# A change to a kernel

A Trainium2 kernel in raw Bass for eight cores. Each change is traced through the code before it is run; then its result is given, and at the end why.

## The inputs

From the reference program:

~~~python
D_MODEL = 1024
BATCH = 4
SEQ = 8192
DEPTH = 1
D_MIX = D_MODEL
D_POOL = D_MIX // 2
D_CONV = D_MIX - D_POOL
POOL_WINDOWS = (2, 4, 8, 16)
N_POOL_GROUPS = len(POOL_WINDOWS)
POOL_GROUP_W = D_POOL // N_POOL_GROUPS
CONV_WIDTH = 31
LN_EPS = 1e-5
DEEPNORM_ALPHA = (2.0 * DEPTH) ** 0.25
DEEPNORM_BETA = (8.0 * DEPTH) ** -0.25
IN_SPLITS = (D_POOL, D_POOL, 2 * D_CONV, D_CONV)
D_IN = sum(IN_SPLITS)
def setup_inputs(seed: int = 0) -> dict:
    key = jax.random.key(seed)
    ks = jax.random.split(key, 20)
    f32 = jnp.float32
    nrm = lambda k, shape, s: (jax.random.normal(k, shape, f32) * s)
    inputs = {
        "x": nrm(ks[0], (BATCH, SEQ, D_MODEL), 1.0),
        "c": nrm(ks[1], (BATCH, D_MODEL), 1.0),
        "w_ada": nrm(ks[2], (D_MODEL, 3 * D_MODEL), 0.5 * D_MODEL ** -0.5),
        "b_ada": nrm(ks[3], (3 * D_MODEL,), 0.01),
        "w_in": nrm(ks[4], (D_MODEL, D_IN), D_MODEL ** -0.5),
        "b_in": nrm(ks[5], (D_IN,), 0.01),
        "w_pool": nrm(ks[6], (N_POOL_GROUPS, POOL_GROUP_W, POOL_GROUP_W), DEEPNORM_BETA * POOL_GROUP_W ** -0.5),
        "b_pool": nrm(ks[7], (N_POOL_GROUPS, POOL_GROUP_W), 0.01),
        "ls_pool": 1.0 + nrm(ks[8], (D_POOL,), 0.02),
        "w_dw": nrm(ks[9], (CONV_WIDTH, 1, D_CONV), CONV_WIDTH ** -0.5),
        "b_dw": nrm(ks[10], (D_CONV,), 0.01),
        "ln_conv_g": 1.0 + nrm(ks[11], (D_CONV,), 0.02),
        "ln_conv_b": nrm(ks[12], (D_CONV,), 0.01),
        "w_pw": nrm(ks[13], (D_CONV, D_CONV), DEEPNORM_BETA * D_CONV ** -0.5),
        "b_pw": nrm(ks[14], (D_CONV,), 0.01),
        "w_out": nrm(ks[15], (D_MIX, D_MODEL), DEEPNORM_BETA * D_MIX ** -0.5),
        "b_out": nrm(ks[16], (D_MODEL,), 0.01),
        "ln_post_g": 1.0 + nrm(ks[17], (D_MODEL,), 0.02),
        "ln_post_b": nrm(ks[18], (D_MODEL,), 0.01),
    }
    return inputs
~~~

## The kernel

This version passes the check below. Parts that the changes do not touch are left out, as marked.

~~~python
import numpy as np
from contextlib import ExitStack
import concourse.bass as bass
import concourse.mybir as mybir
from concourse.bass_utils import run_bass_kernel_spmd
F32 = mybir.dt.float32
BF16 = mybir.dt.bfloat16
AF = mybir.ActivationFunctionType
ALU = mybir.AluOpType
AX = mybir.AxisListType
D = 1024
DIN = 2560
SEQ = 8192
NCORES = 8
TOK = 4096
TT = 512
NSUB = TT // 128
NT = TOK // TT
HL = 32
HU = 16
W = HU + TT
KW = 31
NPH = 8
NV = TT // NPH
# ... lines 25 to 31 left out
C_C, C_BIN, C_BPOOL, C_LS, C_LNG, C_LNB, C_BPW, C_MASK, C_INVC, C_BADA, C_BDW = (
    0, 8, 28, 32, 36, 40, 44, 48, 49, 113, 129)
NCOL = 129 + 32
SEMS = (
    "d_cols", "d_brow", "d_bout", "d_xin0", "d_xin1", "d_xin2", "d_xf0", "d_xf1",
    "d_l0", "d_l1", "d_l2", "d_l3", "d_stl0", "d_stl1", "d_stl2", "d_stl3",
    "d_f0", "d_f1", "d_f2", "d_f3", "d_st0", "d_st1", "d_st2", "d_st3",
    "d_wtab", "d_wa0", "d_wa1", "d_wa2", "d_wa3", "d_wa4", "d_wa5", "d_wa6", "d_wa7", "d_wg",
    "d_win0", "d_win1", "d_win2", "d_win3", "d_win4", "d_wpool", "d_wpw", "d_gpb", "d_wout",
# ... lines 41 to 49 stand in the diff
def pf_groups():
    order = [("mod", 0, 0)]
    for k in range(NT):
        b = k - 1
        order += [("sig", k, j) for j in range(4)]
        if k == 0:
            order += [("sigh", 0, j) for j in range(4)]
        order += [("a", k, j) for j in range(4)]
# ... lines 58 to 75 stand in the diff
            order += [("op", k, i) for i in range(8)]
    return order
def freed_by(key):
    kind, k, i = key
    if kind in ("u", "za", "sig", "zb"):
        return kind, 4 * k + i + 1
    if kind in ("uh", "sigh", "gate"):
        return kind, i + 1
    if kind == "ah":
# ... lines 85 to 98 left out
def build_nc():
    nc = bass.Bass("TRN2", target_bir_lowering=False)
    def din(name, shape):
        return nc.dram_tensor(name, shape, F32, kind="ExternalInput").ap()
    x = din("x", [HL + TOK, D])
    cols = din("cols", [128, NCOL])
    rows = din("rows", [2, 1024])
    wtab = din("wtab", [128, 32 * ND * NPH])
    gpb = din("gpb", [128, 2 * D])
    w_ada = din("w_ada", [D, 3 * D])
    w_in = din("w_in", [D, DIN])
    w_pool = din("w_pool", [4, 128, 128])
    w_pw = din("w_pw", [512, 512])
    w_out = din("w_out", [D, D])
    y = nc.dram_tensor("y", [TOK, D], F32, kind="ExternalOutput").ap()
    with ExitStack() as es:
# ... lines 115 to 118 left out
        S = {n: es.enter_context(nc.semaphore(n)) for n in SEMS}
        colt = sb("colt", [128, NCOL], F32)
        bprow = sb("bprow", [1, D], BF16)
        gpbt = sb("gpbt", [128, 2 * D], F32)
# ... lines 123 to 125 left out
        epst = sb("epst", [128, 1], F32)
# ... lines 127 to 133 left out
        wout = sb("wout", [128, 8, D], BF16)
        wpw = sb("wpw", [128, 4, 512], BF16)
        wpool = sb("wpool", [128, 4, 128], BF16)
# ... lines 137 to 142 left out
        xn = sb("xn", [128, NSUB, D], BF16)
# ... lines 144 to 150 left out
        rstd = sb("rstd", [128, NV], F32)
# ... lines 152 to 162 left out
        yb, ya, szb, sza, pooled, lnv, sig = [av(i) for i in range(7)]
# ... lines 164 to 170 left out
        csq = arena[:, 6, :].rearrange("p (g t) -> p g t", t=NV)
# ... lines 172 to 183 left out
        def col(c, n=1):
            return colt[:, c:c + n]
# ... lines 186 to 193 left out
        wg = fball[:].rearrange("p a b -> p (a b)").bitcast(BF16).rearrange("p (c n) -> p c n", n=D)
        gate = gpbt[:, 0:D]
        boutst = gpbt[0:1, D:2 * D]
# ... lines 197 to 204 left out
        def fslot(n):
            i = n - 4 * (NT - 1)
            if i < 0:
                r = n % NF
                return (fbuf[r], fst[r], fmv[r], fve[r], frs[r], fnm[r], "d_f%d" % r, 16 * (n // NF + 1),
                        "d_st%d" % r, n - NF if n >= NF else None)
            if i < 3:
                return xin[i][:], lst[i], lmv[i], lve[i], lrs[i], lnm[i], "d_l%d" % i, 16, "d_stl%d" % i, None
            return (ubuf[:].rearrange("p a b -> p (a b)")[:, 0:D], fst[3], fmv[3], fve[3], frs[3], fnm[3],
                    "d_l3", 16, "d_stl3", n - NF)
        def sp(e):
            def load_x(n):
                xt, _, _, _, _, _, sem, _, last = xslot(n)
                if last is not None:
                    e.wait_ge(S["xn"], last + 1)
# ... lines 220 to 224 left out
            def load_f(n):
                ft, _, _, _, _, _, sem, _, st, _ = fslot(n)
                i = n - 4 * (NT - 1)
                if i == 3:
                    e.wait_ge(S["pooled"], 4 * NT)
                elif i >= 0:
                    e.wait_ge(S["xn"], 4 * NT + 1)
                elif n >= NF:
                    e.wait_ge(S[st], 16 * (n // NF))
                else:
                    e.wait_ge(S["gmod"], 2)
                r0 = HL + n * 128
                e.dma_start(out=ft, in_=x[r0:r0 + 128, :]).then_inc(S[sem], 16)
            def store(n):
                ft, _, _, _, _, _, _, _, st, _ = fslot(n)
# ... lines 240 to 248 stand in the diff
                    e.wait_ge(S["vh"], 4)
                else:
                    e.wait_ge(S["halov"], k)
                    e.wait_ge(S["cv"], 4 * k)
                for q in range(NPH):
                    e.dma_start(out=v8[NC16 * q:NC16 * (q + 1)].rearrange("p g j t -> p g (j t)"),
                                in_=vsrc[:, q].rearrange("p j t -> p (j t)")).then_inc(S["d_v8"], 16)
            def to_channels(k):
                e.wait_ge(S["cnorm"], k + 1)
                for q in range(NPH):
                    e.dma_start(out=cnb[:, q].rearrange("p j t -> p (j t)"),
                                in_=cbf[NC16 * q:NC16 * (q + 1)].rearrange("p (g j) t -> p g (j t)", j=4)
                                ).then_inc(S["d_cn"], 16)
# ... lines 262 to 272 stand in the diff
                to_phases(k)
                if k + 1 < NT:
                    load_x(nx + 3)
                if b >= 1:
# ... lines 277 to 280 left out
                        load_f(4 * b + s)
                if k + 2 < NT:
                    for s in range(3):
                        load_x(nx + 4 + s)
# ... lines 285 to 290 stand in the diff
                if b >= 0:
                    store(4 * b)
                    store(4 * b + 1)
# ... lines 294 to 305 stand in the diff
                if n >= NB:
                    sem, count = freed_by(groups[n - NB])
                    e.wait_ge(S[sem], count)
                return pF[n % NB]
            def transposes(k, q):
                if q == 0:
                    e.wait_ge(S["xn"], 5 + 4 * k)
                    if k == 0:
                        e.wait_ge(S["hth"], 8)
                    if k == 1:
                        e.wait_ge(S["htr"], 8)
                if q >= 2:
                    if k == 0:
                        e.wait_ge(S["htr"], 2 * (q - 1))
                    else:
                        e.wait_ge(S["ht"], 8 * (k - 1) + 2 * (q - 1))
                for c in (2 * q, 2 * q + 1):
                    for s in range(NSUB):
                        ins = e.transpose(
                            out=pT[q % 2][:, (c % 2) * 512 + s * 128:(c % 2) * 512 + (s + 1) * 128],
                            in_=xn[:, s, c * 128:(c + 1) * 128], identity=ident[:])
                ins.then_inc(S["tr"], 1)
            def in_proj(kind, k, i, m):
                if k == 0:
                    e.wait_ge(S["htm"], 8)
                    e.wait_ge(S["d_win%d" % (m // 4)], 16)
                else:
                    e.wait_ge(S["ht"], 8 * k)
                bk = take(kind, k, i)
                for kc in range(8):
                    ins = e.matmul(bk[:], lhsT=win[:, kc, m * 128:(m + 1) * 128], rhs=hT[:, kc, :],
                                   start=(kc == 0), stop=(kc == 7))
                ins.then_inc(S["ip"], 1)
            def in_proj_halo(kind, i, m):
# ... lines 340 to 342 left out
                for kc in range(8):
                    ins = e.matmul(bk[:, 0:HL], lhsT=win[:, kc, m * 128:(m + 1) * 128], rhs=hTh[:, kc, :],
                                   start=(kc == 0), stop=(kc == 7))
                ins.then_inc(S["iph"], 1)
            def conv(k, i):
                if i == 0:
                    e.wait_ge(S["d_v8"], 128 * (k + 1))
                if k == 0:
                    e.wait_ge(S["wconv"], 2 * i + 2)
                bk = take("cv", k, i)
                for g in range(8):
                    gr = 8 * i + g
                    for d in range(ND):
                        ins = e.matmul(bk[:, g * NV:(g + 1) * NV], lhsT=wconv[:, gr, d, :],
                                       rhs=v8[:, gr // 4, gr % 4, NH - d:NH - d + NV],
                                       start=(d == 0), stop=(d == ND - 1))
                ins.then_inc(S["cv"], 1)
            def stats(k):
                e.wait_ge(S["cvo"], 4 * k + 4)
                bk = take("st", k, 0)
                for gr in range(32):
                    e.matmul(bk[:, 0:NV], lhsT=blk[:], rhs=cbf[:, gr, :], start=(gr == 0), stop=(gr == 31))
                e.wait_ge(S["csq"], 4 * k + 4)
                for gr in range(32):
                    ins = e.matmul(bk[:, NV:2 * NV], lhsT=blk[:], rhs=csq[:, gr, :],
                                   start=(gr == 0), stop=(gr == 31))
                ins.then_inc(S["st"], 1)
# ... lines 370 to 402 left out
            for c in range(8):
                ins = e.transpose(out=pT[0][:, c * HL:(c + 1) * HL], in_=xnh[:, c * 128:(c + 1) * 128],
# ... lines 405 to 412 left out
            for kc in range(8):
                e.wait_ge(S["d_wa%d" % kc], 16)
                for j in range(16):
                    ins = e.matmul(bk[:, j:j + 1], lhsT=wa[kc][:, j * 128:(j + 1) * 128],
                                   rhs=siluc16[:, kc:kc + 1], start=False, stop=(kc == 7 and j == 15))
            ins.then_inc(S["mod"], 1)
            for k in range(NT):
# ... lines 420 to 432 left out
                if k == 1:
                    e.wait_ge(S["rep"], 8)
                    e.wait_ge(S["d_wg"], 16)
                    for h in range(2):
                        bk = take("gate", 0, h)
                        for kc in range(8):
                            ins = e.matmul(bk[:], lhsT=rep[:, kc, :], rhs=wg[:, kc, h * 512:(h + 1) * 512],
                                           start=(kc == 0), stop=(kc == 7))
                        ins.then_inc(S["gmod"], 1)
                if k > 0:
                    pointwise(b)
                    for g in range(4):
# ... lines 445 to 461 stand in the diff
                    in_proj("za", k, j, 4 + j)
# ... lines 463 to 469 stand in the diff
                    out_proj(b, 1)
                    transposes(k + 1, 2)
                    transposes(k + 1, 3)
# ... lines 473 to 484 left out
        def act(e):
            def norm_x(n):
                xt, _, _, _, rs, nm, _, _, _ = xslot(n)
                np_ = HL if n == 0 else 128
                dst = xnh if n == 0 else xn[:, (n - 1) % 4, :]
                if n > 4:
                    e.wait_ge(S["tr"], 4 * ((n - 1) // 4))
                e.wait_ge(S["l_nm"], n + 1)
                e.activation(out=dst, in_=xt[0:np_, :], func=AF.Identity, bias=nm[0:np_, :],
                             scale=rs[0:np_, :]).then_inc(S["xn"], 1)
            def std_x(n):
                _, _, mv, ve_, _, _, _, _, _ = xslot(n)
                np_ = HL if n == 0 else 128
                e.wait_ge(S["l_mv"], n + 1)
                e.activation(out=ve_[0:np_, :], in_=mv[0:np_, 1:2], func=AF.Sqrt, bias=epst[0:np_, :],
                             scale=1.0).then_inc(S["l_ve"], 1)
            def h_out(k, c):
                e.wait_ge(S["tr"], 4 * k + c // 2 + 1)
                if c == 0:
                    e.wait_ge(S["ip"], 20 * k)
                e.activation(out=hT[:, c, :], in_=pT[(c // 2) % 2][:, (c % 2) * 512:(c % 2 + 1) * 512],
                             func=AF.Identity, bias=modcol[:, c:c + 1],
                             scale=modcol[:, 8 + c:9 + c]).then_inc(S["ht"], 1)
            def sig_out(k, j):
# ... lines 509 to 511 left out
                e.activation(out=sig[:, j, :], in_=bank("sig", k, j)[:], func=AF.Sigmoid, bias=col(C_BIN + 12 + j),
                             scale=1.0).then_inc(S["sig"], 1)
            def u_out(k, j):
# ... lines 515 to 517 left out
                e.activation(out=ubuf[:, j, HU:W], in_=bank("u", k, j)[:], func=AF.Identity, bias=col(C_BIN + j),
                             scale=1.0).then_inc(S["u"], 1)
            def square(k, i):
                e.wait_ge(S["cvo"], 4 * k + i + 1)
                e.activation(out=csq[:, 8 * i:8 * i + 8, :], in_=cbf[:, 8 * i:8 * i + 8, :],
                             func=AF.Square).then_inc(S["csq"], 1)
            def za_out(k, j):
                e.wait_ge(S["ip"], 20 * k + 12 + j + 1)
                if k > 0:
                    e.wait_ge(S["ya"], 4 * (k - 1) + j + 1)
                e.activation(out=sza[:, j, :], in_=bank("za", k, j)[:], func=AF.Silu, bias=col(C_BIN + 4 + j),
                             scale=1.0).then_inc(S["za"], 1)
            def zb_out(k, j):
                e.wait_ge(S["ip"], 20 * k + 16 + j + 1)
                if k > 0:
                    e.wait_ge(S["yb"], 4 * (k - 1) + j + 1)
                e.activation(out=szb[:, j, :], in_=bank("zb", k, j)[:], func=AF.Silu, bias=col(C_BIN + 16 + j),
                             scale=1.0).then_inc(S["zb"], 1)
            def std_c(k):
                e.wait_ge(S["var"], k + 1)
                e.activation(out=ve[:], in_=ve[:], func=AF.Sqrt, bias=epst[:], scale=1.0).then_inc(S["std"], 1)
            def lnv_out(k, j):
                e.wait_ge(S["d_cn"], 128 * (k + 1))
                e.activation(out=lnv[:, j, :].rearrange("p (q t) -> p q t", q=NPH), in_=cnb[:, :, j, :],
                             func=AF.Silu, bias=col(C_LNB + j),
                             scale=col(C_LNG + j)).then_inc(S["lnv"], 1)
            def final(n):
# ... lines 545 to 550 stand in the diff
            e.wait_ge(S["init"], 4)
            std_x(0)
            norm_x(0)
            std_x(1)
# ... lines 555 to 569 left out
            for k in range(NT):
                b = k - 1
                nx = 1 + 4 * (k + 1)
                more = k + 1 < NT
                sig_out(k, 0)
                sig_out(k, 1)
                if b >= 1:
                    final(4 * (b - 1) + 2)
                sig_out(k, 2)
                sig_out(k, 3)
                if k == 0:
                    for j in range(4):
                        e.wait_ge(S["iph"], j + 1)
                        e.activation(out=hsig[:, j, :], in_=bank("sigh", 0, j)[:, 0:HL], func=AF.Sigmoid,
# ... lines 584 to 590 stand in the diff
                    e.wait_ge(S["bmask"], 1)
                    for m in range(4):
# ... lines 593 to 618 stand in the diff
                za_out(k, 1)
                if more:
                    norm_x(nx + 3)
                za_out(k, 2)
                za_out(k, 3)
                zb_out(k, 0)
                std_c(k)
                for j in range(1, 4):
                    zb_out(k, j)
                if more:
# ... lines 629 to 632 left out
                    for c in range(4, 8):
                        h_out(k + 1, c)
                    for j in range(4):
                        lnv_out(k, j)
                else:
                    for j in range(4):
                        lnv_out(k, j)
                    final(4 * b)
                if b >= 0:
                    final(4 * b + 1)
# ... lines 643 to 650 stand in the diff
                count[0] += 1
                ins.then_inc(S["dchain"], 1)
            def chained():
                e.wait_ge(S["dchain"], count[0])
            def stats_x(n):
                xt, st, mv, _, _, _, sem, cnt, last = xslot(n)
                np_ = HL if n == 0 else 128
                e.wait_ge(S[sem], cnt)
                e.bn_stats(out=st[0:np_, 0, :], in_=xt[0:np_, 0:512])
                chain(e.bn_stats(out=st[0:np_, 1, :], in_=xt[0:np_, 512:1024]))
                if last is not None:
                    e.wait_ge(S["xn"], last + 1)
                chained()
                e.bn_aggr(out=mv[0:np_, :], in_=st[0:np_].rearrange("p a b -> p (a b)")).then_inc(S["l_mv"], 1)
            def nm_x(n):
                _, _, mv, ve_, rs, nm, _, _, _ = xslot(n)
                np_ = HL if n == 0 else 128
                if n < 5:
                    e.wait_ge(S["l_ve"], n + 1)
                    chain(e.reciprocal(out=rs[0:np_, :], in_=ve_[0:np_, :]))
                    chained()
                else:
                    e.wait_ge(S["l_rs"], n - 4)
                e.wait_ge(S["l_mv"], n + 1)
                e.scalar_tensor_tensor(out=nm[0:np_, :], in0=mv[0:np_, 0:1], scalar=-1.0,
                                       in1=rs[0:np_, :], op0=ALU.mult, op1=ALU.mult).then_inc(S["l_nm"], 1)
# ... lines 677 to 699 left out
                e.scalar_tensor_tensor(out=yak(k)[:, g, :], in0=bank("gl", k, g)[:], scalar=col(C_BPOOL + g),
                                       in1=sza[:, g, :], op0=ALU.add, op1=ALU.mult).then_inc(S["ya"], 1)
# ... lines 702 to 709 left out
            def pooled_out(k, g):
# ... lines 711 to 716 left out
                ins = e.scalar_tensor_tensor(out=pooled[:, g, :], in0=sums[:, HU:W], scalar=1.0 / w,
                                             in1=ubuf[:, g, HU:W], op0=ALU.mult, op1=ALU.subtract)
                if k == 0:
# ... lines 720 to 726 left out
                    ins = e.tensor_tensor(out=pooled[:, g, 0:16], in0=tmph[:, 0:16],
                                          in1=ubuf[:, g, HU:HU + 16], op=ALU.subtract)
                ins.then_inc(S["pooled"], 1)
            def conv_norm(k):
# ... lines 731 to 738 left out
                e.tensor_tensor(out=ve[:], in0=bk[:, NV:2 * NV], in1=ve[:], op=ALU.subtract).then_inc(S["var"], 1)
# ... lines 740 to 742 left out
                e.wait_ge(S["std"], k + 1)
                e.reciprocal(out=rstd[:], in_=ve[:]).then_inc(S["rstd"], 1)
                e.wait_ge(S["rstd"], k + 1)
                e.tensor_tensor(out=cbf[:], in0=cbf[:],
                                in1=rstd[:].unsqueeze(1).broadcast_to([128, 32, NV]),
                                op=ALU.mult).then_inc(S["cnorm"], 1)
            def residual(b, i):
                n, h = 4 * b + i // 2, i % 2
                ft, st, mv, _, _, _, sem, cnt, _, last = fslot(n)
                half = ft[:, h * 512:(h + 1) * 512]
                e.wait_ge(S["op"], 8 * b + i + 1)
                e.wait_ge(S[sem], cnt)
                e.scalar_tensor_tensor(out=half, in0=half, scalar=ALPHA, in1=bank("op", b, i)[:],
                                       op0=ALU.mult, op1=ALU.add).then_inc(S["opev"], 1)
                e.wait_ge(S["opev"], 8 * b + i + 1)
                ins = e.bn_stats(out=st[:, h, :], in_=half)
                if h == 1:
                    chain(ins)
                    chained()
                    if last is not None:
                        e.wait_ge(S["fin"], last + 1)
                    e.bn_aggr(out=mv, in_=st.rearrange("p a b -> p (a b)")).then_inc(S["f_mv"], 1)
            def nm_f(n):
                _, _, mv, _, rs, nm, _, _, _, _ = fslot(n)
                e.wait_ge(S["f_rs"], n + 1)
# ... lines 768 to 779 stand in the diff
                    e.wait_ge(S["gmod"], h + 1)
                    e.tensor_tensor(out=gate[:, h * 512:(h + 1) * 512], in0=bank("gate", 0, h)[:],
                                    in1=gate[:, h * 512:(h + 1) * 512], op=ALU.add).then_inc(S["gate"], 1)
                e.wait_ge(S["gate"], 2)
                e.wait_ge(S["d_bout"], 16)
                for h in range(2):
                    e.tensor_tensor(out=bprow[0:1, h * 512:(h + 1) * 512], in0=gate[0:1, h * 512:(h + 1) * 512],
                                    in1=boutst[0:1, h * 512:(h + 1) * 512], op=ALU.mult).then_inc(S["bprow"], 1)
# ... lines 788 to 799 stand in the diff
            e.memset(onesbf[:], 1.0).then_inc(S["init"], 1)
            e.memset(nhalf[:], -0.5).then_inc(S["init"], 1)
            e.memset(zcol[:], 0.0).then_inc(S["init"], 1)
            e.tensor_copy(out=blk[:].rearrange("p (a b) -> p a b", b=NC16), in_=blkf).then_inc(S["init"], 1)
            e.tensor_reduce(out=repi, in_=identf.rearrange("p (q c) -> p c q", c=NC16), axis=AX.X,
                            op=ALU.add).then_inc(S["repi"], 1)
            def conv_weights(i):
# ... lines 807 to 809 left out
                e.tensor_tensor(
                    out=wconv[:, 4 * i:4 * i + 4].rearrange("p g d (q c) -> p (g d q) c", c=NC16),
                    in0=wtabt[:, 160 * i:160 * (i + 1)].unsqueeze(2).broadcast_to([128, 160, NC16]),
                    in1=repi.unsqueeze(1).broadcast_to([128, 160, NC16]), op=ALU.mult).then_inc(S["wconv"], 1)
# ... lines 814 to 827 left out
            e.tensor_scalar(out=bmask[:], in0=col(C_BIN, 4), scalar1=col(C_MASK), scalar2=None,
                            op0=ALU.mult).then_inc(S["bmask"], 1)
            for i in range(3, 8):
                conv_weights(i)
            e.wait_ge(S["mod"], 1)
            e.tensor_tensor(out=modcol[:], in0=bank("mod", 0, 0)[:, 0:16], in1=col(C_BADA, 16),
                            op=ALU.add).then_inc(S["modcol"], 1)
            e.wait_ge(S["modcol"], 1)
            e.tensor_scalar(out=modcol[:, 8:16], in0=modcol[:, 8:16], scalar1=1.0, scalar2=None,
                            op0=ALU.add).then_inc(S["modcol"], 1)
            e.wait_ge(S["modcol"], 2)
            e.wait_ge(S["htr"], 8)
            for c in range(8):
                e.tensor_scalar(out=hT[:, c, :], in0=hT[:, c, :], scalar1=modcol[:, 8 + c:9 + c],
                                scalar2=modcol[:, c:c + 1], op0=ALU.mult, op1=ALU.add).then_inc(S["htm"], 1)
            e.wait_ge(S["hth"], 8)
            for c in range(8):
                e.tensor_scalar(out=hTh[:, c, :], in0=hTh[:, c, :], scalar1=modcol[:, 8 + c:9 + c],
                                scalar2=modcol[:, c:c + 1], op0=ALU.mult, op1=ALU.add).then_inc(S["htm"], 1)
            e.wait_ge(S["siluc"], 1)
            e.wait_ge(S["init"], 6)
            for c in range(8):
                e.tensor_scalar(out=rep[:, c, :], in0=onesbf[:], scalar1=siluc[:, c:c + 1], scalar2=None,
                                op0=ALU.mult).then_inc(S["rep"], 1)
            for k in range(NT):
# ... lines 853 to 866 stand in the diff
                if k == 0:
                    for j in range(4):
                        e.wait_ge(S["iph"], 4 + j + 1)
                        e.wait_ge(S["sigh"], j + 1)
                        if j > 0:
                            e.wait_ge(S["vh"], j)
                        chain(e.scalar_tensor_tensor(out=tmph[:], in0=bank("ah", 0, j)[:, 0:HL],
                                                     scalar=col(C_BIN + 8 + j), in1=hsig[:, j, :],
                                                     op0=ALU.add, op1=ALU.mult))
# ... lines 876 to 881 stand in the diff
                    gate_row()
                if b >= 0:
                    for mo in range(4):
# ... lines 885 to 911 stand in the diff
                    continue
                if more:
                    for i in range(8):
                        residual(b, i)
                        if i in (3, 5):
                            nm_f(4 * b + (i - 3) // 2)
                    nm_f(4 * b + 2)
                else:
# ... lines 920 to 924 left out
                    nm_f(4 * b + 1)
                    for g in range(4):
                        ya_out(k, g)
                    for i in range(4, 8):
                        residual(b, i)
                    nm_f(4 * b + 2)
# ... lines 931 to 944 stand in the diff
                count[0] += 1
                ins.then_inc(S["pchain"], 1)
            def chained():
                e.wait_ge(S["pchain"], count[0])
            def rs_x(n):
                _, _, mv, ve_, rs, _, _, _, _ = xslot(n)
                e.wait_ge(S["l_mv"], n + 1)
                chain(e.tensor_scalar(out=ve_, in0=mv[:, 1:2], scalar1=EPS, scalar2=None, op0=ALU.add))
                chained()
                e.tensor_tensor(out=rs, in0=ve_, in1=nhalf[:], op=ALU.pow).then_inc(S["l_rs"], 1)
            def rs_f(n):
                _, _, mv, ve_, rs, _, _, _, _, _ = fslot(n)
                e.wait_ge(S["f_mv"], n + 1)
                chain(e.tensor_scalar(out=ve_, in0=mv[:, 1:2], scalar1=EPS, scalar2=None, op0=ALU.add))
                chained()
                e.tensor_tensor(out=rs, in0=ve_, in1=nhalf[:], op=ALU.pow).then_inc(S["f_rs"], 1)
            def window_sums(k, g):
# ... lines 962 to 964 left out
                if 4 * k + g > 0:
                    e.wait_ge(S["pooled"], 4 * k + g)
                a, c = scr[0], scr[1]
                ins = e.tensor_tensor(out=a[:, 1:W], in0=src[:, 1:W], in1=src[:, 0:W - 1], op=ALU.add)
                if w >= 4:
                    chain(ins)
                    chained()
                    ins = e.tensor_tensor(out=c[:, 3:W], in0=a[:, 3:W], in1=a[:, 1:W - 2], op=ALU.add)
                if w >= 8:
                    chain(ins)
                    chained()
                    ins = e.tensor_tensor(out=a[:, 7:W], in0=c[:, 7:W], in1=c[:, 3:W - 4], op=ALU.add)
                if w >= 16:
                    chain(ins)
                    chained()
                    ins = e.tensor_tensor(out=c[:, 15:W], in0=a[:, 15:W], in1=a[:, 7:W - 8], op=ALU.add)
                ins.then_inc(S["wsum"], 1)
            def halo_u(k):
                e.wait_ge(S["pooled"], 4 * k)
                e.tensor_copy(out=ubuf[:, :, 0:HU], in_=ubuf[:, :, TT:TT + HU]).then_inc(S["halou"], 1)
            def halo_v(k):
                e.wait_ge(S["d_v8"], 128 * k)
                e.tensor_copy(out=vsrc[:, :, :, 0:NH], in_=vsrc[:, :, :, NV:NV + NH]).then_inc(S["halov"], 1)
            def affine(n):
                ft = fslot(n)[0]
                if n == 0:
                    e.wait_ge(S["d_gpb"], 16)
                e.wait_ge(S["fin"], n + 1)
                chain(e.tensor_tensor(out=ft, in0=ft, in1=gpbt[:, 0:D], op=ALU.mult))
                chained()
                e.tensor_tensor(out=ft, in0=ft, in1=gpbt[:, D:2 * D], op=ALU.add).then_inc(S["aff"], 1)
            e.dma_start(out=wtabt, in_=wtab[:, :]).then_inc(S["d_wtab"], 16)
            for kc in range(8):
                e.dma_start(out=wa[kc], in_=w_ada[kc * 128:(kc + 1) * 128, 0:2048]).then_inc(S["d_wa%d" % kc], 16)
                if kc == 1:
# ... lines 1000 to 1004 left out
                    chain(e.affine_select(out=blkf, in_=blkf, pattern=[[-NC16, NPH], [0, NC16]],
                                          compare_op=ALU.is_ge, fill=0.0, base=0, channel_multiplier=1))
                    chained()
                    e.affine_select(out=blkf, in_=blkf, pattern=[[NC16, NPH], [0, NC16]],
                                    compare_op=ALU.is_ge, fill=0.0, base=NC16 - 1,
                                    channel_multiplier=-1).then_inc(S["identf"], 1)
            for g in (3, 2, 0, 1, 4):
# ... lines 1012 to 1017 stand in the diff
                more = k + 1 < NT
                if b >= 1:
                    rs_f(4 * (b - 1) + 3)
                if more:
                    if k == 0:
                        e.wait_ge(S["init"], 4)
                    rs_x(nx)
                if b >= 1:
                    affine(4 * (b - 1) + 2)
                if more:
                    rs_x(nx + 1)
                if b >= 1:
                    affine(4 * (b - 1) + 3)
# ... lines 1031 to 1050 stand in the diff
                window_sums(k, 3)
                if more:
                    halo_u(k + 1)
                    halo_v(k + 1)
                if k == 1:
                    e.wait_ge(S["fold"], 8)
                    e.wait_ge(S["bprow"], 2)
                    e.dma_start(out=gpbt[:], in_=gpb[:, :]).then_inc(S["d_gpb"], 16)
                if b >= 0:
                    rs_f(4 * b)
                    rs_f(4 * b + 1)
                    affine(4 * b)
                    rs_f(4 * b + 2)
                    affine(4 * b + 1)
            b = NT - 1
# ... lines 1066 to 1077 stand in the diff
            block.vector(dve)
            block.gpsimd(pool)
            block.sync(sp)
    return nc
_NC_CACHE = {}
def _pack_inputs(inp, core):
    b, half = core // 2, core % 2
# ... lines 1085 to 1112 left out
    rows = np.stack([b_ada[2048:3072], np.asarray(inp["b_out"], f32)])
# ... lines 1114 to 1135 left out
        b, half = i // 2, i % 2
        out[b, half * TOK:(half + 1) * TOK] = res.results[i]["y"]
    return out
~~~

## The check

Each version is built for the chip and then run in the instruction-level simulator with its race detector on. The run must end, and the outputs must be finite and agree with the reference within bounds. A version can fail by a data race, a semaphore race, a deadlock, NaN or inf, wrong values, a read of memory that it has not written, or a refusal by the build. The simulator fills memory that was never written with NaN and refuses most reads of bytes that still belong to an earlier tile.

## Change 1, to the kernel above

~~~diff
--- before.py
+++ after.py
@@ -41,9 +41,9 @@
     "d_v8", "d_cn",
     "trh", "tr", "mod", "gmod", "iph", "ip", "cv", "st", "pw", "gl", "op",
     "siluc", "l_ve", "xn", "hth", "htr", "ht", "uh", "u", "za", "sigh", "sig", "zb",
-    "csq", "std", "lnv", "fin",
+    "csq", "std", "lnv", "f_std", "fin",
     "init", "repi", "wconv", "bmask", "modcol", "rep", "gate", "bprow", "fold", "htm", "l_mv", "l_nm",
-    "pooled", "cvo", "var", "rstd", "cnorm", "vh", "v", "yb", "ya", "opev", "f_mv", "f_nm", "affd",
+    "pooled", "cvo", "var", "rstd", "cnorm", "vh", "v", "yb", "ya", "opev", "f_mv", "f_nm", "timesg", "affd",
     "dchain",
     "identf", "l_rs", "halou", "halov", "wsum", "f_rs", "aff", "pchain",
 )
@@ -58,18 +58,16 @@
         if k == 0:
             order += [("ah", 0, j) for j in range(4)]
             order += [("uh", 0, j) for j in range(4)]
-            order += [(kind, 0, j) for kind in ("u", "za", "zb", "cv") for j in range(4)]
-            order += [("st", 0, 0)]
-            continue
         if k == 1:
             order += [("gate", 0, 0), ("gate", 0, 1)]
-        order += [("pw", b, j) for j in range(4)] + [("gl", b, j) for j in range(4)]
+        if k > 0:
+            order += [("pw", b, j) for j in range(4)] + [("gl", b, j) for j in range(4)]
         order += [(kind, k, j) for kind in ("u", "cv", "za") for j in range(4)]
         order += [("st", k, 0)]
         order += [("zb", k, j) for j in range(4)]
-        if k < NT - 1:
+        if 0 < k < NT - 1:
             order += [("op", b, i) for i in range(8)]
-        else:
+        elif k > 0:
             order += [("op", b, i) for i in range(4)]
             order += [("pw", k, j) for j in range(4)] + [("gl", k, j) for j in range(4)]
             order += [("op", b, i) for i in range(4, 8)]
@@ -240,9 +238,12 @@
                 i = n - 4 * (NT - 1)
                 if i < 2:
                     e.wait_ge(S["aff"], n + 1)
+                    e.dma_start(out=y[n * 128:(n + 1) * 128, :], in_=ft).then_inc(S[st], 16)
                 else:
-                    e.wait_ge(S["affd"], i - 1)
-                e.dma_start(out=y[n * 128:(n + 1) * 128, :], in_=ft).then_inc(S[st], 16)
+                    for h in range(2):
+                        e.wait_ge(S["affd"], 2 * (i - 2) + h + 1)
+                        e.dma_start(out=y[n * 128:(n + 1) * 128, h * 512:(h + 1) * 512],
+                                    in_=ft[:, h * 512:(h + 1) * 512]).then_inc(S[st], 16)
             def to_phases(k):
                 e.wait_ge(S["v"], 4 * k + 4)
                 if k == 0:
@@ -262,11 +263,10 @@
             e.dma_start(out=colt[:], in_=cols[:, :]).then_inc(S["d_cols"], 16)
             for n in range(5):
                 load_x(n)
-            e.wait_ge(S["mod"], 1)
+            e.wait_ge(S["d_win3"], 16)
+            e.wait_ge(S["d_win2"], 16)
             for n in range(5, 8):
                 load_x(n)
-            e.dma_start(out=gate, in_=rows[0:1, :].broadcast_to([128, D])).then_inc(S["d_brow"], 16)
-            e.dma_start(out=boutst, in_=rows[1:2, :]).then_inc(S["d_bout"], 16)
             for k in range(NT):
                 b = k - 1
                 nx = 1 + 4 * (k + 1)
@@ -285,6 +285,9 @@
                 if k == NT - 1:
                     for s in range(3):
                         load_f(4 * k + s)
+                if k == 0:
+                    e.dma_start(out=gate, in_=rows[0:1, :].broadcast_to([128, D])).then_inc(S["d_brow"], 16)
+                    e.dma_start(out=boutst, in_=rows[1:2, :]).then_inc(S["d_bout"], 16)
                 to_channels(k)
                 if k == NT - 1:
                     load_f(4 * k + 3)
@@ -294,12 +297,12 @@
             b = NT - 1
             store(4 * (b - 1) + 2)
             store(4 * (b - 1) + 3)
-            for s in range(4):
+            for s in (0, 2, 1, 3):
                 store(4 * b + s)
             for r in range(NF):
                 e.wait_ge(S["d_st%d" % r], 16 * (NT - 1))
             for r in range(4):
-                e.wait_ge(S["d_stl%d" % r], 16)
+                e.wait_ge(S["d_stl%d" % r], 16 if r < 2 else 32)
         def pe(e):
             def take(kind, k, i):
                 n = place[kind, k, i]
@@ -445,17 +448,6 @@
                         group_linear(b, g)
                 for j in range(4):
                     in_proj("u", k, j, j)
-                if k == 0:
-                    for j in range(4):
-                        in_proj("za", k, j, 4 + j)
-                    for j in range(4):
-                        in_proj("zb", k, j, 16 + j)
-                    for i in range(4):
-                        conv(k, i)
-                    for q in range(4):
-                        transposes(1, q)
-                    stats(k)
-                    continue
                 for i in range(4):
                     conv(k, i)
                 for j in range(4):
@@ -463,7 +455,10 @@
                 stats(k)
                 for j in range(4):
                     in_proj("zb", k, j, 16 + j)
-                if k < NT - 1:
+                if k == 0:
+                    for q in range(4):
+                        transposes(1, q)
+                elif k < NT - 1:
                     transposes(k + 1, 0)
                     transposes(k + 1, 1)
                     out_proj(b, 0)
@@ -545,6 +540,10 @@
                 ft, _, _, _, rs, nm, _, _, _, _ = fslot(n)
                 e.wait_ge(S["f_nm"], n + 1)
                 e.activation(out=ft, in_=ft, func=AF.Identity, bias=nm, scale=rs).then_inc(S["fin"], 1)
+            def std_f(i):
+                _, _, mv, ve_, _, _, _, _, _, _ = fslot(4 * (NT - 1) + i)
+                e.wait_ge(S["f_mv"], 4 * (NT - 1) + i + 1)
+                e.activation(out=ve_, in_=mv[:, 1:2], func=AF.Sqrt, bias=epst[:], scale=1.0).then_inc(S["f_std"], 1)
             e.wait_ge(S["d_cols"], 16)
             e.activation(out=siluc[:], in_=col(C_C, 8), func=AF.Silu).then_inc(S["siluc"], 1)
             e.activation(out=siluc16[:], in_=col(C_C, 8), func=AF.Silu).then_inc(S["siluc"], 1)
@@ -584,7 +583,7 @@
                                      bias=col(C_BIN + 12 + j), scale=1.0).then_inc(S["sigh"], 1)
                 if b >= 1:
                     final(4 * (b - 1) + 3)
-                if more:
+                if more and k > 0:
                     norm_x(nx)
                     norm_x(nx + 1)
                 if k == 0:
@@ -593,26 +592,15 @@
                         e.wait_ge(S["iph"], 8 + m + 1)
                         e.activation(out=ubuf[:, m, 0:HU], in_=bank("uh", 0, m)[:, HL - HU:HL], func=AF.Identity,
                                      bias=bmask[:, m:m + 1], scale=col(C_MASK)).then_inc(S["uh"], 1)
+                    norm_x(nx)
                 u_out(k, 0)
                 if more:
-                    norm_x(nx + 2)
+                    norm_x(nx + 1 if k == 0 else nx + 2)
                 u_out(k, 1)
                 u_out(k, 2)
                 u_out(k, 3)
                 if k == 0:
-                    for j in range(4):
-                        za_out(k, j)
-                    for j in range(4):
-                        zb_out(k, j)
-                    for i in range(4):
-                        square(k, i)
-                    norm_x(nx + 3)
-                    for c in range(8):
-                        h_out(k + 1, c)
-                    std_c(k)
-                    for j in range(4):
-                        lnv_out(k, j)
-                    continue
+                    norm_x(nx + 2)
                 for i in range(4):
                     square(k, i)
                 za_out(k, 0)
@@ -643,8 +631,12 @@
             b = NT - 1
             final(4 * (b - 1) + 2)
             final(4 * (b - 1) + 3)
-            for s in range(4):
-                final(4 * b + s)
+            std_f(0)
+            final(4 * b)
+            std_f(1)
+            final(4 * b + 1)
+            std_f(2)
+            std_f(3)
         def dve(e):
             count = [0]
             def chain(ins):
@@ -768,12 +760,24 @@
                 e.wait_ge(S["f_mv"], n + 1)
                 e.scalar_tensor_tensor(out=nm, in0=mv[:, 0:1], scalar=-1.0, in1=rs,
                                        op0=ALU.mult, op1=ALU.mult).then_inc(S["f_nm"], 1)
-            def last_affine(n):
-                ft = fslot(n)[0]
-                e.wait_ge(S["fin"], n + 1)
-                chain(e.tensor_tensor(out=ft, in0=ft, in1=gpbt[:, 0:D], op=ALU.mult))
-                chained()
-                e.tensor_tensor(out=ft, in0=ft, in1=gpbt[:, D:2 * D], op=ALU.add).then_inc(S["affd"], 1)
+            def rs_last(i):
+                _, _, _, ve_, rs, _, _, _, _, _ = fslot(4 * (NT - 1) + i)
+                e.wait_ge(S["f_std"], i + 1)
+                e.reciprocal(out=rs, in_=ve_).then_inc(S["f_rs"], 1)
+            def last_times_g(i):
+                ft, _, mv, _, _, _, _, _, _, _ = fslot(4 * (NT - 1) + i)
+                e.wait_ge(S["f_mv"], 4 * (NT - 1) + i + 1)
+                e.scalar_tensor_tensor(out=ft, in0=ft, scalar=mv[:, 0:1], in1=gpbt[:, 0:D],
+                                       op0=ALU.subtract, op1=ALU.mult).then_inc(S["timesg"], 1)
+            def last_plus_b(i):
+                ft, _, _, _, rs, _, _, _, _, _ = fslot(4 * (NT - 1) + i)
+                e.wait_ge(S["f_rs"], 4 * (NT - 1) + i + 1)
+                e.wait_ge(S["timesg"], i - 1)
+                for h in range(2):
+                    half = ft[:, h * 512:(h + 1) * 512]
+                    e.scalar_tensor_tensor(out=half, in0=half, scalar=rs,
+                                           in1=gpbt[:, D + h * 512:D + (h + 1) * 512],
+                                           op0=ALU.mult, op1=ALU.add).then_inc(S["affd"], 1)
             def gate_row():
                 e.wait_ge(S["d_brow"], 16)
                 for h in range(2):
@@ -788,12 +792,9 @@
             def fold(kc):
                 if kc == 0:
                     e.wait_ge(S["d_wout"], 16 * 8)
-                if kc < 4:
-                    ins = e.scalar_tensor_tensor(out=wout[:, kc, :], in0=wout[:, kc, :], scalar=col(C_LS + kc),
-                                                 in1=gate, op0=ALU.mult, op1=ALU.mult)
-                else:
-                    ins = e.tensor_tensor(out=wout[:, kc, :], in0=wout[:, kc, :], in1=gate, op=ALU.mult)
-                ins.then_inc(S["fold"], 1)
+                e.scalar_tensor_tensor(out=wout[:, kc, :], in0=wout[:, kc, :],
+                                       scalar=col(C_LS + kc) if kc < 4 else 1.0,
+                                       in1=gate, op0=ALU.mult, op1=ALU.mult).then_inc(S["fold"], 1)
             e.wait_ge(S["identf"], 4)
             e.tensor_copy(out=ident[:], in_=identf).then_inc(S["init"], 1)
             e.memset(epst[:], EPS).then_inc(S["init"], 1)
@@ -853,14 +854,14 @@
                 b = k - 1
                 nx = 1 + 4 * (k + 1)
                 more = k + 1 < NT
-                if more:
+                if more and k > 0:
                     stats_x(nx)
                     stats_x(nx + 1)
                 if b >= 1:
                     nm_f(4 * (b - 1) + 3)
                 glu(k, 0)
                 glu(k, 1)
-                if more:
+                if more and k > 0:
                     nm_x(nx)
                 glu(k, 2)
                 glu(k, 3)
@@ -876,6 +877,9 @@
                         chained()
                         e.tensor_scalar(out=vsrc[:, :, j, 0:NH], in0=phases(tmph[:]), scalar1=col(C_MASK),
                                         scalar2=None, op0=ALU.mult).then_inc(S["vh"], 1)
+                    stats_x(nx)
+                    stats_x(nx + 1)
+                    nm_x(nx)
                 if more:
                     nm_x(nx + 1)
                 if k == 1:
@@ -885,27 +889,35 @@
                         yb_out(b, mo)
                     for g in range(4):
                         ya_out(b, g)
+                if k == 1:
+                    fold(0)
+                    fold(1)
                 if more:
                     stats_x(nx + 2)
                     nm_x(nx + 2)
-                    stats_x(nx + 3)
-                if k == 1:
-                    fold(0)
-                    fold(1)
+                    if k > 0:
+                        stats_x(nx + 3)
                 pooled_out(k, 0)
                 conv_out(k, 0)
                 conv_out(k, 1)
                 if k == 1:
                     fold(2)
-                if more:
+                if more and k > 0:
                     nm_x(nx + 3)
                 pooled_out(k, 1)
                 conv_out(k, 2)
                 conv_out(k, 3)
+                if k == 0:
+                    stats_x(nx + 3)
+                    nm_x(nx + 3)
+                if k == 1:
+                    fold(3)
+                    fold(4)
+                    fold(5)
                 pooled_out(k, 2)
                 if k == 1:
-                    for kc in range(3, 8):
-                        fold(kc)
+                    fold(6)
+                    fold(7)
                 conv_norm(k)
                 pooled_out(k, 3)
                 if k == 0:
@@ -931,14 +943,22 @@
                     residual(k, 0)
                     residual(k, 1)
                     nm_f(4 * b + 3)
-                    for i in range(2, 8):
-                        residual(k, i)
-                        if i in (3, 5):
-                            nm_f(4 * k + (i - 3) // 2)
-                    nm_f(4 * k + 2)
-                    nm_f(4 * k + 3)
-                    last_affine(4 * k + 2)
-                    last_affine(4 * k + 3)
+                    residual(k, 2)
+                    rs_last(0)
+                    nm_f(4 * k)
+                    residual(k, 3)
+                    residual(k, 4)
+                    rs_last(1)
+                    nm_f(4 * k + 1)
+                    residual(k, 5)
+                    last_times_g(2)
+                    residual(k, 6)
+                    rs_last(2)
+                    last_plus_b(2)
+                    residual(k, 7)
+                    last_times_g(3)
+                    rs_last(3)
+                    last_plus_b(3)
         def pool(e):
             count = [0]
             def chain(ins):
@@ -1012,6 +1032,15 @@
                 e.dma_start(out=win[:, :, g * 512:(g + 1) * 512],
                             in_=w_in[:, g * 512:(g + 1) * 512].rearrange("(k p) n -> p k n", p=128)
                             ).then_inc(S["d_win%d" % g], 16)
+            e.dma_start(out=wpw[:], in_=w_pw.rearrange("(k p) n -> p k n", p=128)).then_inc(S["d_wpw"], 16)
+            e.dma_start(out=wpool[:], in_=w_pool.rearrange("g c d -> c g d")).then_inc(S["d_wpool"], 16)
+            e.wait_ge(S["xn"], 5)
+            e.dma_start(out=wg, in_=w_ada[:, 2048:3072].rearrange("(k p) n -> p k n", p=128)
+                        ).then_inc(S["d_wg"], 16)
+            e.wait_ge(S["mod"], 1)
+            for kc in range(8):
+                e.dma_start(out=wout[:, kc, :],
+                            in_=w_out[kc * 128:(kc + 1) * 128, :]).then_inc(S["d_wout"], 16)
             for k in range(NT):
                 b = k - 1
                 nx = 1 + 4 * (k + 1)
@@ -1031,20 +1060,11 @@
                 if k == 0:
                     e.wait_ge(S["uh"], 4)
                     e.wait_ge(S["wconv"], 8)
+                    rs_x(nx + 2)
                 window_sums(k, 0)
-                if k == 0:
-                    e.wait_ge(S["d_v8"], 128)
-                    e.dma_start(out=wpw[:], in_=w_pw.rearrange("(k p) n -> p k n", p=128)).then_inc(S["d_wpw"], 16)
-                    e.dma_start(out=wpool[:], in_=w_pool.rearrange("g c d -> c g d")).then_inc(S["d_wpool"], 16)
-                    e.wait_ge(S["xn"], 5)
-                    e.dma_start(out=wg, in_=w_ada[:, 2048:3072].rearrange("(k p) n -> p k n", p=128)
-                                ).then_inc(S["d_wg"], 16)
-                    e.wait_ge(S["mod"], 1)
-                    for kc in range(8):
-                        e.dma_start(out=wout[:, kc, :],
-                                    in_=w_out[kc * 128:(kc + 1) * 128, :]).then_inc(S["d_wout"], 16)
                 if more:
-                    rs_x(nx + 2)
+                    if k > 0:
+                        rs_x(nx + 2)
                     rs_x(nx + 3)
                 window_sums(k, 1)
                 window_sums(k, 2)
@@ -1066,12 +1086,8 @@
             rs_f(4 * (b - 1) + 3)
             affine(4 * (b - 1) + 2)
             affine(4 * (b - 1) + 3)
-            rs_f(4 * b)
-            rs_f(4 * b + 1)
             affine(4 * b)
             affine(4 * b + 1)
-            rs_f(4 * b + 2)
-            rs_f(4 * b + 3)
         with nc.Block() as block:
             block.tensor(pe)
             block.scalar(act)
~~~

### Trace

1. Hunks in order.
 - SEMS gains `f_std` and `timesg`.
 - `pf_groups` puts tile 0 in the common bank order: u, cv, za, st, zb.
 - `store` writes tiles 30 and 31 in halves against `affd`.
 - SP replaces its early `mod` wait by `d_win3` and `d_win2`, moves the `gate` and `boutst` loads into k = 0, stores in order 0, 2, 1, 3, and ends on 32 for `d_stl2` and `d_stl3`.
 - PE drops its k = 0 branch and runs `transposes(1, q)` after zb.
 - ACT adds `std_f`, drops its k = 0 branch, moves `norm_x(5..8)`, and ends with std_f and final interleaved.
 - DVE replaces `last_affine` by `rs_last`, `last_times_g` and `last_plus_b`, changes `fold`, and moves `stats_x(5)`, `stats_x(6)`, `nm_x(5)`, `stats_x(8)` and `nm_x(8)` in tile 0.
 - POOL moves the wpw, wpool, wg and wout loads before its loop, moves `rs_x(7)`, and drops the last `rs_f` calls.

2. Bank order. For k = 0 the list after uh is u, cv, za, st, zb. PE issues u, `conv(0, i)`, za, `stats(0)`, zb, then the transposes, which take pT and not pF. Both sequences match. The `op` entries are guarded by `0 < k < NT - 1` and `elif k > 0`, and PE's `if k == 0` skips out_proj. `ip` still counts sig 1-4, a 5-8, u 9-12, za 13-16, zb 17-20, so `20 * k + 12 + j + 1` in `za_out` holds.

3. Last stores. Tile 30 (i = 2) waits `affd` 1 and 2, tile 31 waits 3 and 4. DVE increments twice in `last_plus_b(2)`, then twice in `last_plus_b(3)`. Each tile has two DMAs of 16, so the final value is 32, which matches the wait.

4. SP at k = 0. Could the moved gate DMA starve `gate_row`? It comes after `to_phases(0)` and the loads of 8, 9, 10 and 11, and before `to_channels(0)`. `gate_row` runs in DVE only at k = 1. The parked loads wait on `xn`, which ACT raises in tile 0 without touching the gate. No cycle arises by itself, provided tile 0 finishes.

5. POOL's weight loads. The removed waits are `d_v8` 128; `xn` 5 and `mod` 1 remain in front of wg and wout. wg lies over fball; whether another early tenant sits there or under wpw is in lines left out, so nothing is decided from it. `mod` is raised by PE from the wa loads, which POOL has already issued, so POOL's new earlier wait on it can end.

6. ACT in tile 0. After sig, sigh and uh come `norm_x(5)`, u0, `norm_x(6)`, u1-u3, `norm_x(7)`, square 0-3, za0, za1, `norm_x(8)`. `norm_x(8)` waits `l_nm` 9. `transposes(1, 0)` waits `xn` 9, after zb. All these depend on DVE reaching `nm_x(8)`.

7. DVE in tile 0, with nx = 5. The order is now: glu 0-3; the ah part; `stats_x(5)`, `stats_x(6)`, `nm_x(5)`, `nm_x(6)`; `stats_x(7)`, `nm_x(7)`; `pooled_out(0, 0)`; `conv_out(0, 0)`, `conv_out(0, 1)`; `pooled_out(0, 1)`; `conv_out(0, 2)`, `conv_out(0, 3)`; `stats_x(8)`, `nm_x(8)`; `pooled_out(0, 2)`. The guard `if k > 0: stats_x(nx + 3)` removes the old place, which was before `pooled_out(0, 0)`.
 `l_mv` rises once per `stats_x`: n = 0..4 give 5, and n = 5, 6, 7 bring it to 8. It becomes 9 only at `stats_x(8)`.

8. POOL in tile 0: `rs_x(5)`, `rs_x(6)`, waits on uh 4 and wconv 8, `rs_x(7)`, `window_sums(0, 0)`, then `if more:` skips `rs_x(nx + 2)` and runs `rs_x(8)`, then `window_sums(0, 1)`.
 Does `rs_x(7)` close? It needs `l_mv` 8, from `stats_x(7)`, which DVE runs before any pooled_out. It then gives `l_rs` 3, which meets `nm_x(7)`. This part is sound.

9. Does `rs_x(8)` close? Its first wait is `e.wait_ge(S["l_mv"], n + 1)`, so 9. By step 7 that needs `stats_x(8)`, which stands behind `pooled_out(0, 1)` on DVE. `pooled_out(0, 1)` reads `sums[:, HU:W]`, the window sums that POOL builds in scr; `window_sums(0, 1)` raises `wsum` to 2 only after `rs_x(8)` in POOL's program.
 The wait inside `pooled_out` falls in lines 711-716, left out. The printed lines still constrain it: `window_sums` ends with `ins.then_inc(S["wsum"], 1)`, and the reader is another engine. The Trainium skill's architecture page says engines run in parallel and synchronize only through semaphores, so a version that passes a race detector has to hold `pooled_out(0, 1)` until that sum is done.
 The cycle: POOL at `rs_x(8)` waits for DVE's `stats_x(8)`; DVE at `pooled_out(0, 1)` waits for POOL's `window_sums(0, 1)`. Neither sequencer passes its own wait.

10. Could another increment lift `l_mv` to 9? Only `stats_x` raises it among the printed lines, and `stats_x(9)` belongs to tile 1. In the version before, `stats_x(8)` ran before `pooled_out(0, 0)`, so POOL's wait was satisfied. For k = 3, `stats_x(nx + 3)` still precedes `pooled_out(3, 0)`, so later tiles would be free of the cycle. Tile 0 alone has it, on every schedule.

11. The tail, briefly. `f_rs` now has two writers: POOL for n = 0..27 and DVE for 28..31. DVE's `nm_f(27)` waits 28 before `rs_last(0)`, so the sources are ordered. `rs_last(1)` waits `f_std` 2; ACT reaches `std_f(1)` after `final(28)`, which needs `f_nm` 29 from the `nm_f(28)` already run. `last_times_g(2)` waits `f_mv` 31, raised by `residual(k, 5)` just before it. `last_plus_b(2)` waits `timesg` 1, and tile 31 waits 2. Operands are SBUF tensors with [128, 1] scalars, legal on VectorE.

12. `fold` with scalar 1.0 for kc >= 4 equals the former product. All eight folds come before `conv_norm(1)`, so POOL's `fold` 8 wait at k = 1 is reachable from that order.

13. Weighing. The tail, the stores and the bank order hold. The tile-0 move leaves `rs_x(8)` ahead of `window_sums(0, 1)` while `stats_x(8)` moved behind `pooled_out(0, 1)`. That mutual wait is certain and met in the first tile, before any tail code. The forecast is a deadlock.

Verdict before the run: it deadlocks (chance of passing: 3 in 100).

### Result

The version deadlocked.

~~~text
DeadlockException: Deadlock detected!
simulate(): machine quiescent with 5 timeline(s) still parked — deadlock:
  Core 0: DVE waits for PL, PL waits for DVE.
  Core 0: DVE is stuck at I-6057 (EventSemaphore, just before kernel.py:709): wsum (Sem204) is 1 and must be >= 2. PL I-7561 (TensorTensor, kernel.py:992) would add 1, but comes 8 instructions after I-7553, where PL is stuck; 30 more instructions would add to it.
  Core 0: PL is stuck at I-7553 (EventSemaphore, just before kernel.py:972): l_mv (Sem183) is 8 and must be >= 9. DVE I-6074 (BNStatsAggregate, kernel.py:656) would add 1, but comes 17 instructions after I-6057, where DVE is stuck; 24 more instructions would add to it.
  Core 0: PE is stuck at I-703 (EventSemaphore, just before kernel.py:367): cvo (Sem186) is 2 and must be >= 4. DVE I-6066 (TensorTensor, kernel.py:698) would add 1, but comes 9 instructions after I-6057, where DVE is stuck; 29 more instructions would add to it.
  Core 0: SP is stuck at I-8138 (EventSemaphore, just before kernel.py:222): xn (Sem158) is 8 and must be >= 9. ACT I-5135 (Activation, kernel.py:488) would add 1, but comes 10 instructions after I-5125, where ACT is stuck; 24 more instructions would add to it.
  Core 0: ACT is stuck at I-5125 (EventSemaphore, just before kernel.py:517): cvo (Sem186) is 2 and must be >= 3. DVE I-6066 (TensorTensor, kernel.py:698) would add 1, but comes 9 instructions after I-6057, where DVE is stuck; 29 more instructions would add to it.
~~~

## Trying a fix

Step 9 names this cycle: POOL stands in `rs_x(8)` with `l_mv` 8 of 9, DVE before `pooled_out(0, 1)` with `wsum` 1 of 2. Moving only POOL's `rs_x(8)` behind `window_sums(0, 1)` keeps the change's new DVE order, so it is preferred to restoring `stats_x(8)`.

~~~diff
--- before.py
+++ after.py
@@ -1063,9 +1063,10 @@
                     rs_x(nx + 2)
                 window_sums(k, 0)
-                if more:
-                    if k > 0:
-                        rs_x(nx + 2)
+                if more and k > 0:
+                    rs_x(nx + 2)
                     rs_x(nx + 3)
                 window_sums(k, 1)
+                if k == 0:
+                    rs_x(nx + 3)
                 window_sums(k, 2)
                 window_sums(k, 3)
~~~

Of the printed waits, `window_sums(0, 1)` now needs only `pooled` 1, so `wsum` reaches 2 and DVE proceeds to `stats_x(8)`. Then `rs_x(8)` gets `l_mv` 9 and supplies `l_rs` 4 before `window_sums(0, 2)`, which DVE needs only after `nm_x(8)`. Later tiles keep their order. The remaining risk is a fault the hang hid: the moved `gate` load, whose earlier tenants are not printed, and the new tail. Its counts agree, so a pass is likely. Chance of passing: 87 in 100.

The patched version passed the check.

The run confirms that the cycle is gone and that no second fault stops the check; the patched version was not run on a chip. The patch cures the fault and keeps DVE's new order. It gives up POOL's `rs_x(8)` before `window_sums(0, 1)` in tile 0. Moving `stats_x(8)` back ahead of `pooled_out(0, 1)` on DVE would break the same cycle, but that was not run. "needs only `pooled` 1" is a guess, since lines 962 to 964 are left out. The tail was not tested alone.

## Why change 1 failed

Each engine's program stops at a wait until the count arrives; the rule comes from the code and the message. Before the change POOL also ran `rs_x(8)` ahead of `window_sums(0, 1)`, but `stats_x(nx + 3)` stood ahead of `pooled_out(k, 0)` on DVE, so `l_mv` 9 could arrive. The change put `stats_x(8)` behind `pooled_out(0, 1)`, which waits for that window sum. On a chip (not run) the same waits would hang: the Trainium skill's "Debugging Trainium Hangs" lists unsatisfiable semaphore waits as a cause.

The trace in hindsight. The forecast of a deadlock was right. Step 9 decided it, with step 7's recount of `l_mv`.

Step 6 is false in "All these depend on DVE reaching `nm_x(8)`": of the calls listed only `norm_x(8)` waits for `l_nm` 9, and `transposes(1, 0)` follows it through `xn` 9. The message shows `xn` at 8, so `norm_x(5)` to `norm_x(7)` had completed.

Step 9 inferred the `wsum` wait in `pooled_out`, which is left out; the message confirms it. Step 5 left the earlier weight loads undecided; the patched version keeps them and passes, which settles them for the simulator only.

To carry over. When a statistics call on one engine is moved past calls that wait for another engine, list that other engine's program and check that its wait on the moved result does not stand ahead of what those calls wait for, separately for each tile whose order differs.
